# A change to a kernel

A Trainium2 kernel in Tile. Each change is traced through the code before it is run; then its result is given, and at the end why.

## The inputs

From the reference program:

~~~python
D_MODEL = 1024
BATCH = 1
SEQ = 512
DEPTH = 1
DEC_BATCH = 8
DEC_SEQ = 1
PAST_LEN = 4096
PAGE_SIZE = 128
HEAD_DIM = 64
D_MIX = D_MODEL
C_CONV = D_MIX // 2
D_ATT = D_MIX - C_CONV
N_HEADS = D_ATT // HEAD_DIM
N_KV_HEADS = 2
GRP = N_HEADS // N_KV_HEADS
KV_W = N_KV_HEADS * HEAD_DIM
CONV_W = 31
CMP_LEN = 32
CMP_STRIDE = 16
N_SUB = CMP_LEN // CMP_STRIDE
CMP_HID = 2 * HEAD_DIM
SEL_BLK = 64
TOPK = 16
WINDOW = 512
ROT_DIM = HEAD_DIM // 4
ROPE_THETA = 500000.0
D_FF = 2816
N_IN = 2 * C_CONV + D_ATT + 6 * KV_W + 3 * N_HEADS
QBLK = 64
NEG_INF = -1e30
FORCE_BONUS = 1e4
EPS = 1e-6
kernel_name = 'hybrid_conformer_conv_nsa_macaron_step'
_first_inputs = setup_inputs
_narrow_inputs = setup_inputs
~~~

The reference program's inputs, by name, type and shape:

~~~text
x_prompt: float32 [1, 512, 1024]
x_sample: float32 [8, 1, 1024]
cache_k_cmp: float32 [1, 320, 128, 2, 64]
cache_v_cmp: float32 [1, 320, 128, 2, 64]
cache_k_sel: float32 [1, 320, 128, 2, 64]
cache_v_sel: float32 [1, 320, 128, 2, 64]
state_k_win: float32 [1, 8, 512, 2, 64]
state_v_win: float32 [1, 8, 512, 2, 64]
state_conv: float32 [1, 8, 30, 512]
page_table: int32 [8, 32]
ffn1_norm: float32 [1, 1024]
ffn1_w_in: float32 [1, 1024, 5632]
ffn1_w_out: float32 [1, 2816, 1024]
mix_norm: float32 [1, 1024]
w_in: float32 [1, 1024, 2328]
conv_w: float32 [1, 31, 512]
conv_b: float32 [1, 512]
conv_ln_g: float32 [1, 512]
conv_ln_b: float32 [1, 512]
q_norm: float32 [1, 64]
k_cmp_norm: float32 [1, 64]
k_sel_norm: float32 [1, 64]
k_win_norm: float32 [1, 64]
cmp_k_pos: float32 [1, 32, 64]
cmp_k_w1: float32 [1, 32, 64, 128]
cmp_k_w2: float32 [1, 128, 64]
cmp_v_pos: float32 [1, 32, 64]
cmp_v_w1: float32 [1, 32, 64, 128]
cmp_v_w2: float32 [1, 128, 64]
out_norm_conv: float32 [1, 512]
out_norm_attn: float32 [1, 512]
w_out: float32 [1, 1024, 1024]
ffn2_norm: float32 [1, 1024]
ffn2_w_in: float32 [1, 1024, 5632]
ffn2_w_out: float32 [1, 2816, 1024]
final_norm: float32 [1, 1024]
~~~

## The kernel

This version passes the check below. Parts that the changes do not touch are left out, as marked.

~~~python
from contextlib import ExitStack
import numpy as np
import concourse.bass as bass
import concourse.tile as tile
from concourse import mybir
from concourse._compat import with_exitstack
F32 = mybir.dt.float32
F32R = mybir.dt.float32r
BF16 = mybir.dt.bfloat16
I32 = mybir.dt.int32
AF = mybir.ActivationFunctionType
ALU = mybir.AluOpType
AX = mybir.AxisListType
D, DFF, KD, NF = 1024, 2816, 8, 22
T, TP, TS, TH = 520, 512, 8, 260
NB = 8
EPS = 1e-6
GROUPS = ((0, 8), (8, 7), (15, 7))
WCAP = 2240
TABLES = (AF.Exp, AF.Silu, AF.Sigmoid, AF.Sqrt)
from functools import partial
BIAS = -.5
MG = 3
LT = .15
TB = 0.0
# ... lines 26 to 33 stand in the diff
TR = 0.0
PG = 8
NT = 2
def _constants():
    p = np.arange(128)
    items = {}
    def rot(pos):
        half = 8
        inv = np.float32(500000.0) ** (-(np.arange(half, dtype=np.float32) * np.float32(2.0) / np.float32(16)))
        ang = pos.astype(np.float32)[..., None] * inv.astype(np.float32)
        c, s = np.cos(ang).astype(np.float32), np.sin(ang).astype(np.float32)
        return np.concatenate([c, c], -1), np.concatenate([-s, s], -1)
    items["ident"] = np.eye(128)
    items["ones"] = np.ones((128, 128))
    pos = np.stack([tt * 128 + p if tt < 4 else np.full(128, 4096) for tt in range(5)], 1)
    c, s = rot(pos)
    items["cc"], items["ss"] = c, s
    c, s = rot(np.stack([(nt * 128 + p) * 16 + 31 for nt in range(2)], 1))
    items["ccc"], items["ssc"] = c, s
    n = np.arange(32)
    ok = (n[None, None, :] * 16 + 31 <= (np.arange(4) * 128)[None, :, None] + p[:, None, None]) & (n < 31)
    items["mc01"] = ok[:, 0].astype(np.float32)
    cs, st = np.arange(256)[:, None] * 16, np.arange(64)[None, :] * 64
    ov = np.clip(np.minimum(cs + 32, st + 64) - np.maximum(cs, st), 0, None) / 32.0
    items["ov"] = ov.reshape(2, 128, 64).transpose(1, 0, 2)
    items["bo"] = (p[:, None] // 4 == p[None, :] // 8) & (p[:, None] < 64)
    items["bo128"] = p[:, None] // 8 == np.arange(16)[None, :]
    items["e8"] = (np.arange(64)[None, :] // 8 == p[:, None])
    items["gm"] = np.repeat((p[:, None] % 8 == np.arange(8)[None, :])[:, :, None], 3, 2)
    i = (p % 8)[:, None] * 8 + np.arange(8)[None, :]
    items["tri"] = np.arange(64)[None, None, :] < i[:, :, None]
    items["iom"] = (p % 8)[:, None] == np.arange(8)[None, :]
    items["bonus"] = np.tile(np.where((np.arange(64) == 0) | (np.arange(64) == 63), 1e4, 0.0), (128, 1))
    items["iota15"] = np.tile(np.arange(15), (128, 1))
    items["blko"] = np.tile((np.arange(8) % 2) * 8, (128, 1))
    items["pmod8"] = (p % 8)[:, None]
    items["m4"] = 32 * ((p % 32)[:, None] // 8 == np.arange(4)[None, :])
    items["coff"] = ((p % 8) * 4 + p // 32)[:, None]
    items["diag"] = np.where(p[None, :] > p[:, None], -1e30, 0.0)
    items["mcadd"] = np.where(ok, 0.0, -1e30)
    cols, off = [], {}
    o = 0
    for k, v in items.items():
        v = np.asarray(v, np.float32)
        off[k] = (o, v.shape[1:])
        v = v.reshape(128, -1)
        o += v.shape[1]
        cols.append(v)
    off["_c16"] = off["diag"][0]
    return np.ascontiguousarray(np.concatenate(cols, 1)), off
class Clock:
    LAT = {"PE": 0.0, "DVE": 0.08, "ACT": 0.03, "POOL": 0.08}
    def __init__(self):
        self.free = {k: 0.0 for k in self.LAT}
        self.cur, self.last, self.table = 0.0, None, None
    def op(self, kind, cost):
        if self.last is not None:
            self.cur += self.LAT[kind] if self.last == kind else LT
        self.cur = self.free[kind] = max(self.cur, self.free[kind]) + cost
        self.last = kind
    def at(self, t):
        self.cur, self.last = t, None
class Engine:
    def __init__(self, eng, kind, clock):
        self.eng, self.kind, self.clock = eng, kind, clock
    def __getattr__(self, name):
        fn = getattr(self.eng, name)
        def call(*a, **k):
            r = fn(*a, **k)
            self.clock.op(self.kind, self.cost(name, a, k))
            return r
        return call
    def cost(self, name, a, k):
        out = k["out"] if "out" in k else a[0]
        n = int(np.prod(out.shape[1:]))
        if self.kind == "PE":
            if name == "transpose":
                return 0.11
            if a[1].dtype == F32:
                return max(0.107 if a[1].shape[-1] <= 16 else 0.214, n / 600.0)
# ... lines 114 to 174 left out
def tile_step(ctx: ExitStack, tc: tile.TileContext, I, O, off):
    nc = tc.nc
    clock = Clock()
    PE, DVE, ACT, POOL = [Engine(e, k, clock) for e, k in (
        (nc.tensor, "PE"), (nc.vector, "DVE"), (nc.scalar, "ACT"), (nc.gpsimd, "POOL"))]
# ... lines 180 to 184 left out
    def new(tag, shape, dt=F32, name=None, bufs=None):
        kw = {"bufs": bufs} if bufs else {}
        return sb.tile([128] + list(shape), dt, name=name or tag, tag=tag, **kw)
# ... lines 188 to 207 left out
    def bc(ap, dim, n):
        a = ap.unsqueeze(dim)
        s = list(a.shape)
# ... lines 211 to 248 left out
    raws = {}
    seqs = [(kv, b) for kv in "kv" for b in range(NB)]
    def gather(i):
        kv, b = seqs[i]
        raw = new(("A1", "A4")[i % 2], [8, 512], F32, "craw")
        for c in range(8):
            POOL.indirect_dma_start(
                out=raw[:, c, :], out_offset=None, in_=ctab[kv],
                in_offset=bass.IndirectOffsetOnAxis(ap=idxc[:, b * 8 + c:b * 8 + c + 1], axis=0))
        raws[i] = raw
# ... lines 259 to 345 left out
    def w_split(upto):
        while wst["s"] <= min(upto, len(specs) - 1):
# ... lines 348 to 351 left out
            if c in pool_low:
                acp(h[:, :n], x[:, :n])
                POOL.tensor_tensor(l[:, :n], x[:, :n], f(h[:, :n]), op=ALU.subtract)
# ... lines 355 to 373 left out
    def x_load(t_):
        x_ = new(("WH", "WL")[t_ % 2], [WCAP], F32, "xtok", 2)
        SP.dma_start(x_[:, :1024], I["x_prompt"][0, t_ * 128:(t_ + 1) * 128, :])
        xt.append(x_)
        if t_ == 3:
            x_ = new("B0", [1024], F32, "xtok")
            SP.dma_start(x_[:8], I["x_sample"][:, 0, :])
            xt.append(x_)
    def x_trans(k):
        pb = bank(2, 3)
        for t_ in range(4):
            PE.transpose(pb[:, t_ * 128:(t_ + 1) * 128], xt[t_][:, k * 128:(k + 1) * 128], ident)
        acp(X[:, k, :512], pb)
        if k == 7:
            p1 = bank(4, 5)
            for k in range(8):
                PE.transpose(p1[:, k * 8:k * 8 + 8], xt[4][:8, k * 128:(k + 1) * 128], ident[:8, :8])
            cp(X[:, :, 512:], p1[:, :64].rearrange("p (k b) -> p k b", k=8))
    def cols_a():
        p0 = bank(4, 5)
        for j in range(2):
            PE.transpose(p0[:, 16 * j:16 + 16 * j], perow[:16, j, :], ident[:16, :16])
        cp(pecol.rearrange("p a b -> p (a b)"), p0[:, :32])
    def cols_b():
        p0 = bank(4, 5)
        PE.transpose(p0[:, :44], grow[:44], ident[:44, :44])
        PE.transpose(p0[:, 64:64 + 124], cwrow[:124], ident[:124, :124])
        cp(gcol, p0[:, :44])
        cp(cwcol.rearrange("p a b -> p (a b)"), p0[:, 64:64 + 124])
    def more_consts():
        SP.dma_start(cf[:, i1:i2], I["consts"][:, i1:i2])
        for j, nm in enumerate(("q_norm", "k_sel_norm", "k_win_norm", "k_cmp_norm")):
            SP.dma_start(gq[:, j, :], I[nm].to_broadcast([128, 64]))
    def bf_consts():
        c16t = tmp([256])
        SP.dma_start(c16t, I["consts"][:, c16:c16 + 256])
        cp(identb, ident)
        cp(diagb, c16t[:, :128])
        cp(mcaddb.rearrange("p a b -> p (a b)"), c16t[:, 128:])
    w1h, w1l = {}, {}
    def w1_split(kv, i_, part=None):
        if kv not in w1h:
            if kv == "k":
                w1h[kv], w1l[kv] = new("A2a", [16, 128], F32R, "w1h"), new("A2b", [16, 128], F32R, "w1l")
            else:
                t = new("A3", [2, 16, 128], F32R, "w1hl")
                w1h[kv], w1l[kv] = t[:, 0], t[:, 1]
        p = slice(i_ % 2 * 8 + i_ // 2 * 2, i_ % 2 * 8 + i_ // 2 * 2 + 2)
        if part != 1:
            acp(w1h[kv][:, p], w1r[kv][:, p])
        if part != 0:
            tt(w1l[kv][:, p], w1r[kv][:, p], f(w1h[kv][:, p]), ALU.subtract)
    def w1_bias(kv):
        j = "kv".index(kv)
        pb = bank(4, 5)
        for q in range(16):
            mm(pb[:1, :128], pecol[:, j, q:q + 1], w1r[kv][:, q, :], q == 0, q == 15)
        hrow = new("et", [128], F32, "hrow", 2)
        acp(hrow[:1], pb[:1, :128])
        pb = bank(4, 5)
        PE.transpose(pb[:, :1], hrow[:1, :128], ident[:1, :1])
        acp(hb[:, j:j + 1], pb[:, :1])
    d1, d2 = new("D1", [4, 2, 258], F32R, "hl"), new("D2", [4, 2, 258], F32R, "hl2")
    hls = [(d[:, 2 * i], d[:, 2 * i + 1]) for d in (d1, d2) for i in range(2)]
    for d in (d1, d2):
        DVE.memset(f(d)[:, :, :, 256:258], 0.0)
    kcr = new("D0", [2, NB, 128], F32, "kcr")
    vcs = new("B1", [2, NB, 128], F32, "vcs")
    vsp = dr.tile([128, 2, NB, 128], F32, name="vsp", tag="vsp")
    hl_i = [0]
    def cmp_second(sv, kv, dst, b, *tags):
        pb = bank(*tags or (4, 5))
        for g in range(2):
            for nt in range(2):
                o = (nt * 2 + g) * 64
                mm(pb[:, o:o + 64], sv[:, g * 256 + nt * 128:g * 256 + nt * 128 + 128], w2[:, "kv".index(kv), :],
                   True, True)
        acp(dst[:, :, b, :], pb[:, :256].rearrange("p (a c) -> p a c", a=2))
    soft = []
    def compress():
        steps = [(i, kt) for i in range(len(seqs)) for kt in range(8)]
        tts, bufs = {}, {}
        def stage_t(n):
            if n >= len(steps):
                return
            i, kt = steps[n]
            if kt == 0 and i + 1 < len(seqs):
                gather(i + 1)
            raw = raws[i].rearrange("p c (s g h j) -> p s h g c j", s=4, g=2, h=2)
            t_ = tmp([2, 256])
            DVE.transpose(t_.rearrange("p g (c i) -> p g c i", c=8), raw[:, kt // 2, kt % 2])
            bufs[n] = hls[n % 4]
            acp(bufs[n][0][:, :, :256], t_)
            tts[n] = t_
        def stage_l(n):
            if n < len(steps):
                H, L = bufs[n]
                tt(L[:, :, :256], tts.pop(n), f(H[:, :, :256]), ALU.subtract)
        at = {4: [more_consts], 5: [cols_b], 9: [bf_consts]}
        at[20] = [lambda: w1r.__setitem__("v", load_w1("v", "raw"))]
        for q in range(8):
            at[29 + 4 * q] = [lambda q=q: w1_split("v", q, 0)]
            at[31 + 4 * q] = [lambda q=q: w1_split("v", q, 1)]
        for q in range(4):
            at.setdefault(44 + q, []).append(lambda q=q: x_load(q))
        at.setdefault(42, []).append(lambda: w1_bias("v"))
        for k in range(8):
            at.setdefault(56 + k, []).append(lambda k=k: x_trans(k))
            at.setdefault(64 + 3 * k, []).append(lambda k=k: xp_sq(k))
            at.setdefault(96 + 4 * k if k < 4 else 110 + 2 * k, []).append(lambda k=k: xp_scale(k))
            at.setdefault(97 + 4 * k if k < 4 else 111 + 2 * k, []).append(lambda k=k: xp_low(k))
        for q in range(4):
            at.setdefault(87 + 2 * q, []).append(lambda q=q: xp_norm(q))
        at.setdefault(96, []).append(lambda: w_dma(1))
        at.setdefault(U0, []).append(u_start)
        for i_ in range(8):
            at.setdefault(US + UD * i_, []).append(u_more)
        cols_a()
        for q in range(8):
            w1_split("k", q)
        w1_bias("k")
        stage_t(0)
        stage_l(0)
        stage_t(1)
        pend, ph = None, None
        for n, (i, kt) in enumerate(steps):
            kv, b = seqs[i]
            j = "kv".index(kv)
            stage_t(n + 2)
            stage_l(n + 1)
            if kt == 0:
                ph = bank(0, 1)
            H, L = bufs.pop(n)
            for m in range(2):
                q = m * 8 + kt
                mm3(ph, (w1h[kv][:, q, :], w1l[kv][:, q, :]), (H[:, :, m:m + 256], L[:, :, m:m + 256]),
                    kt == 0 and m == 0, kt == 7 and m == 1)
            if kt == 1 and pend:
                cmp_second(*pend)
                pend = None
            if kt == 7:
                sv = tmp([512])
                ACT.activation(sv, ph, AF.Silu, bias=hb[:, j:j + 1])
                pend = (sv, kv, kcr if kv == "k" else vcs, b)
            for x_ in at.get(n, ()):
                x_()
        def last():
            cmp_second(*pend, 5)
            SP.dma_start(vsp, vcs)
        soft.append(last)
    U1, X1 = [], {}
    def g1(k):
        o = g_off["ffn1_norm"] + k
        return gcol[:, o:o + 1]
    def xp_scale(k):
        if k == 0:
            X1["h"] = rows("A2", 8, F32R, "xh")
            X1["l"] = Rows([new("B0", [4, T], F32R, "xl"), None])
        if k == 4:
            X1["l"].tiles[1] = new("A1", [8, T], F32R, "xl")
        t = X1["t"] = tmp([T])
        tt(t, X[:, k], R["r0"], ALU.mult)
        acp(X1["h"][:, k], t, scale=g1(k))
    def xp_low(k):
        DVE.scalar_tensor_tensor(X1["l"][:, k], X1["t"], g1(k), f(X1["h"][:, k]), op0=ALU.mult, op1=ALU.subtract)
    def u_start():
        U1.append(Units(0, KINDS1))
    def u_more():
        U1[0].more()
        U1[0].lows()
    def xp_sq(k):
# ... lines 545 to 547 left out
        else:
            sq = tmp([T])
            ACT.activation(sq, X[:, k], AF.Square)
            POOL.tensor_tensor(R["acc"], R["acc"], sq, op=ALU.add)
# ... lines 552 to 557 left out
    R = {}
# ... lines 559 to 581 left out
        r = new("r", [T])
        norm_root(r, src, n)
        for h in range(2):
            DVE.reciprocal(r[:, h * TH:(h + 1) * TH], r[:, h * TH:(h + 1) * TH])
        return r
    HALF = (slice(0, TH), slice(TH, T))
    later = []
    def flush(keep=0):
        while len(later) > keep:
            later.pop(0)()
    def proj_pair(hv, lv, xh, xl, h):
        out = []
        for s_ in range(2):
            pb = bank(0, 1, 2, 3)
            for k in range(8):
                mm3(pb[:, :TH], (hv[:, k, s_], lv[:, k, s_]), (xh[:, k, HALF[h]], xl[:, k, HALF[h]]),
                    k == 0, k == 7)
            out.append(pb[:, :TH])
        return out
    def glu_view(w):
        return [t[:, :2048].rearrange("p (k h e) -> p k h e", k=8, h=2) for t in w]
    class Units:
        def __init__(self, c0, kinds):
            self.c, self.list, self.pp, self.hl, self.low = c0, [], 0, {}, []
            self.pf, self.n, self.kind, self.credit = PF if c0 else 8, {}, {}, 0.0
            for (j0, n), ks in zip(GROUPS, kinds):
                for j in range(n + 4):
                    self.n[c0] = 2048 if j < n else n * 256
                    self.kind[c0] = ks[j] if j < n else "O"
                    self.list += [(c0, q) for q in range(7 if self.kind[c0] == "S" else 4)]
                    c0 += 1
            m = len(self.list)
            self.left = [min(2, m - i_) for i_ in range(0, m, 2)]
        def source(self, c, q):
            if self.kind[c] != "S":
                m = min(512, self.n[c] - q * 512)
                return wraw[c][:, q * 512:q * 512 + m]
            v = wraw[c][:, :2048].rearrange("p (k h e) -> p k h e", k=8, h=2)
            b11, b12, b21, b22 = v[:, 0:4, 0], v[:, 0:4, 1], v[:, 4:8, 0], v[:, 4:8, 1]
            if q == 1:
                tt(b11, b12, b11, ALU.subtract)
                self.t2 = tmp([4, 128])
                tt(self.t2, b22, b11, ALU.subtract)
            if q == 2:
                tt(b12, b22, b12, ALU.subtract)
            if q == 5:
                tt(b21, b21, self.t2, ALU.subtract)
            return (b11, self.t2 if q else None, b12, b11, b21, b21, b22)[q]
        def more(self):
            i_ = self.pp
            if i_ >= len(self.list) or (i_ % 2 == 0 and i_ >= 8 and self.left[i_ // 2 - 4]):
                return False
            c, q = self.list[i_]
            if c not in wraw:
                return False
            if i_ % 2 == 0:
                self.cur = new(("WH", "WL")[i_ // 2 % 2], [2, 2, 512], F32R, "wb", 2)
            x = self.source(c, q)
            h, l = [self.cur[:, i_ % 2, s_, :int(np.prod(x.shape[1:]))] for s_ in range(2)]
            if len(x.shape) == 3:
                h, l = [t.rearrange("p (k e) -> p k e", k=4) for t in (h, l)]
            acp(h, x)
            if i_ < self.pf:
                POOL.tensor_tensor(l, x, f(h), op=ALU.subtract)
            else:
                self.low.append((l, x, h))
            self.hl[c, q] = h, l, i_ // 2
            if q == (6 if self.kind[c] == "S" else 3):
                self.low.append(c)
            self.pp += 1
            return True
        def pace(self, rate):
            self.credit = min(self.credit + rate, 2.5)
            self.lows()
            while self.credit >= 1 and self.more():
                self.credit -= 1
                if self.credit >= 1:
                    self.lows()
        def need(self, c, q):
            while (c, q) not in self.hl:
                self.lows()
                assert self.more()
                self.credit -= 1
        def lows(self):
            while self.low:
                x_ = self.low.pop(0)
                if isinstance(x_, int):
                    wraw.pop(x_)
                    w_dma(x_ + 2)
                else:
                    l, x, h = x_
                    tt(l, x, f(h), ALU.subtract)
        def parts(self, c, k, o, n=128):
            return [t[:, k % 2 * 256 + o:k % 2 * 256 + o + n] for t in self.hl[c, k // 2][:2]]
        def used(self, c, q):
            self.left[self.hl.pop((c, q))[2]] -= 1
    class Sums:
        def __init__(self, s12, s34, blocks=None, b21=None):
            self.s = [(t[0].rearrange("p k (a t) -> p k a t", a=2), t[1].rearrange("p k (a t) -> p k a t", a=2))
                      for t in (s12, s34)]
            self.b, self.b21 = blocks, b21
        def get(self, i_, kk):
            return [t[:, kk, i_ % 2] for t in self.s[i_ // 2]]
        def prep(self, kk, r, gname):
            gc = [gcol[:, g_off[gname] + kk + o:g_off[gname] + kk + o + 1] for o in (0, 4)]
            xs_, st = [], []
            def one():
                for o in (0, 1):
                    x_ = tmp([T])
                    DVE.scalar_tensor_tensor(x_, X[:, kk + 4 * o], gc[o], r, op0=ALU.mult, op1=ALU.mult)
                    xs_.append(x_)
            def two():
                a, b = xs_
                for i_ in range(2):
                    st.append(tmp([2, TH]))
                for o_, p_, q_, op in ((st[0][:, 0], a[:, HALF[1]], b[:, HALF[1]], ALU.add),
                                       (st[0][:, 1], None, a[:, HALF[0]], ALU.subtract),
                                       (st[1][:, 0], a[:, HALF[0]], a[:, HALF[1]], ALU.subtract),
                                       (st[1][:, 1], b[:, HALF[0]], None, ALU.subtract)):
                    POOL.tensor_tensor(o_, st[0][:, 0] if p_ is None else p_, st[0][:, 1] if q_ is None else q_, op=op)
# ... lines 702 to 717 stand in the diff
            DVE.scalar_tensor_tensor(x_, X[:, kk, HALF[1]], gc, r[:, HALF[1]], op0=ALU.mult, op1=ALU.mult)
            h, l = self.b21
            acp(h[:, kk], x_)
            tt(l[:, kk], x_, f(h[:, kk]), ALU.subtract)
    def ffn(U, xh, xl, normed, make, gname, bg, next_prep, g_tiles, tail=None, out=(), last=None):
        c, q_ = U.c, 0
        plan = {}
        r = R["r0"] if normed else new("r", [T])
        SX = None
        def put(at, *fs):
            plan.setdefault(at, []).extend(fs)
        def step(work, kind):
            nonlocal q_
            U.pace(RATE[kind])
            work()
            for x_ in plan.pop(q_, ()):
                x_()
            q_ += 1
        def recip(i_):
            DVE.reciprocal(r[:, i_ * 130:i_ * 130 + 130], r[:, i_ * 130:i_ * 130 + 130])
        if not normed:
            put(0, lambda: norm_root(r, R["acc"], D, (6, 7)), partial(recip, 0), partial(recip, 1))
            put(1, partial(recip, 2), partial(recip, 3))
        while soft:
            put(0, soft.pop(0))
        def sums():
            nonlocal SX
# ... lines 745 to 752 stand in the diff
            if un or SX is None or not SX.b:
                return xh[:, k, HALF[h]], xl[:, k, HALF[h]]
            return [t[:, k % 4] for t in (SX.b21 if (h, k // 4) == (1, 0) else SX.b[h + k // 4])]
        def evac(o, j, g, un):
            for h in range(2):
                t = tmp([2, TH])
                def gate(t=t, pa=o[0, h], h=h):
                    if un:
                        tt(t[:, 0], pa, r[:, HALF[h]], ALU.mult)
                        pa = t[:, 0]
                    ACT.activation(t[:, 0], pa, AF.Silu)
                def value(t=t, pb=o[1, h], h=h, g=g[h][0]):
                    if un:
                        tt(t[:, 1], pb, r[:, HALF[h]], ALU.mult)
                        pb = t[:, 1]
                    tt(t[:, 1], pb, t[:, 0], ALU.mult)
                    acp(g, t[:, 1])
                def low(t=t, g=g[h][0], l=g[h][1]):
                    tt(l, t[:, 1], f(g), ALU.subtract)
                put(q_ + h, gate, value)
                put(q_ + h + 1, low)
        def plain(c, j, bk, G):
            un = not normed and SX is None or U.c + 3 >= c and not normed
            o = {(s_, h): bk[s_ * 2 + h] for s_ in range(2) for h in range(2)}
            for q in range(4):
                def prods():
                    U.need(c, q)
                    for k in (2 * q, 2 * q + 1):
                        for s_ in range(2):
                            w_ = U.parts(c, k, s_ * 128)
                            for h in range(2):
                                mm3(o[s_, h], w_, inp(k, h, un), k == 0, k == 7)
                step(prods, "P")
                U.used(c, q)
            evac(o, j, [G(j, h) for h in range(2)], un)
        def seven(c, j, bk, G):
            p_, q2, r_, s_ = bk
            u, ta, tb = tmp([2, TH]), tmp([2, TH]), tmp([2, TH])
            ga, gb = G(j, 0), G(j, 1)
            def a(h, kh):
                return lambda kk: inp(kh * 4 + kk, h, False)
            def s(i_):
                return lambda kk: SX.get(i_ - 1, kk)
            s0 = q_
            put(s0 + 1, lambda: acp(u[:, 0], p_))
            put(s0 + 2, lambda: tt(u[:, 0], q2, u[:, 0], ALU.add))
            put(s0 + 3, lambda: tt(u[:, 1], r_, u[:, 0], ALU.add))
            put(s0 + 4, lambda: tt(tb[:, 1], s_, u[:, 1], ALU.add))
            put(s0 + 5, lambda: ACT.activation(ta[:, 0], p_, AF.Silu))
            put(s0 + 6, lambda: tt(tb[:, 0], r_, u[:, 0], ALU.add),
                lambda: ACT.activation(tb[:, 0], tb[:, 0], AF.Silu))
            put(s0 + 7, lambda: tt(ta[:, 1], s_, u[:, 0], ALU.add), lambda: tt(ta[:, 1], ta[:, 1], ta[:, 0], ALU.mult),
                lambda: acp(ga[0], ta[:, 1]), lambda: tt(tb[:, 1], tb[:, 1], tb[:, 0], ALU.mult),
                lambda: acp(gb[0], tb[:, 1]))
            put(s0 + 8, lambda: tt(ga[1], ta[:, 1], f(ga[0]), ALU.subtract),
                lambda: tt(gb[1], tb[:, 1], f(gb[0]), ALU.subtract))
            for q, (o, x_, first, end) in enumerate((
                    (p_, a(0, 0), True, False), (q2, s(2), True, True), (r_, s(3), True, False),
                    (s_, s(1), True, False), (p_, a(0, 1), False, True), (r_, a(1, 1), False, True),
                    (s_, s(4), False, True))):
                def prods():
                    U.need(c, q)
                    h_, l_ = U.hl[c, q][:2]
                    w2_ = [t if len(t.shape) == 3 else t.rearrange("p (k e) -> p k e", k=4) for t in (h_, l_)]
                    for kk in range(4):
                        mm3(o, (w2_[0][:, kk], w2_[1][:, kk]), x_(kk), first and kk == 0, kk == 3)
                step(prods, "S")
                U.used(c, q)
        for gi, (j0, n) in enumerate(GROUPS):
            G = g_tiles(n)
            for j in range(n):
                o_ = (j + (0 if n == 8 else 1)) % 2 * 4
                bk = [ps.tile([128, 512], F32, name="pb", tag="b%d" % (o_ + s_))[:, :TH] for s_ in range(4)]
                if U.kind[c] == "S":
                    if SX.b21 is None and SX.b:
                        SX.b21 = make(True)
                        for kk in range(4):
                            put(q_ + 6 * kk + 1, partial(SX.rest, kk, r, gname))
                    seven(c, j, bk, G)
                else:
# ... lines 833 to 853 left out
            for i_ in range(4):
                put(q_ + i_ // 2, partial(add, po4[i_], i_ // 2, i_ % 2))
                if gi == 2 and tail:
                    put(q_ + i_ // 2, partial(tail, i_ // 2, i_ % 2))
# ... lines 858 to 860 left out
            for d2 in range(1, 4):
                end = tail and gi == 2 and d2 == 3
                for i_ in range(4):
# ... lines 864 to 873 left out
                    if late:
                        put(q_ + 1, partial(add, po, dt, h))
# ... lines 876 to 890 left out
        U.lows()
    def either(o_, a, b, op):
        n = int(np.prod(o_.shape[1:]))
        fast = clock.free["DVE"] <= clock.free["POOL"] + 0.0012 * n
        (DVE if fast else POOL).tensor_tensor(o_, a, b, op=op)
    def small(n):
        return new("sm", [16], F32, "sm", 8)[:, :n]
    def head_norm_ops(src, dst, n, gain, cc, ss, np_=128, r=None, rr=None):
# ... lines 899 to 906 left out
        x_ = tmp([2, n, 16]) if n > 4 else R["rot"][:, :32 * n].rearrange("p (a n e) -> p a n e", a=2, n=n)
        a16, t16 = x_[:, 0], x_[:, 1]
# ... lines 909 to 937 left out
        for i_ in range(8):
# ... lines 939 to 955 left out
    for i_ in range(4):
# ... lines 957 to 1030 left out
    POOL.memset(Qall, 0.0)
# ... lines 1032 to 1122 left out
        for i_, a in enumerate(aps):
# ... lines 1124 to 1192 left out
    CV, KT = {}, {}
    def t_move():
        for b in range(0, 8, 2):
            if b < 4:
                acp(KTq[:, b:b + 2], KTc[:, b:b + 2])
            else:
                POOL.tensor_copy(KTq[:, b:b + 2], KTc[:, b:b + 2])
# ... lines 1200 to 1204 left out
    def tap_d(ct, w_):
        c_, x_ = CV["c"][:, ct, :512], u[:, ct, w_:w_ + 512]
        if w_ == 0:
            o = g_off["conv_b"] + ct
            DVE.tensor_scalar(c_, x_, cwcol[:, 0, ct:ct + 1], gcol[:, o:o + 1], op0=ALU.mult, op1=ALU.add)
        else:
            DVE.scalar_tensor_tensor(c_, x_, cwcol[:, w_, ct:ct + 1], c_, op0=ALU.mult, op1=ALU.add)
    def tap_p(ct, w_):
        c_, x_ = CV["c"][:, ct, :512], u[:, ct, w_:w_ + 512]
        if w_ == 0:
            o = g_off["conv_b"] + ct
            ACT.activation(c_, x_, AF.Identity, scale=cwcol[:, 0, ct:ct + 1], bias=gcol[:, o:o + 1])
# ... lines 1217 to 1222 left out
        acp(pr, x_, scale=cwcol[:, w_, ct:ct + 1])
        POOL.tensor_tensor(c_, c_, pr, op=ALU.add)
    def t_taps():
        while True:
# ... lines 1227 to 1233 left out
            for w_ in range(31):
                while True:
                    t0, fr = clock.cur, clock.free
                    td, tp = fr["DVE"], max(fr["ACT"], fr["POOL"] - 0.75)
# ... lines 1238 to 1259 left out
        for i_, _ in enumerate(s_cmp()):
# ... lines 1261 to 1305 left out
    def kv_eval(pb, c, t_, i_):
# ... lines 1307 to 1325 left out
        for i_, _ in enumerate(head_norm_ops(src, kn, 2, gq[:, c, :], cc[:, t_], ss[:, t_], np_, rc)):
# ... lines 1327 to 1332 left out
        kk = tmp([2, 2, 2, 64], F32R)
        for g in range(2):
            acp(kk[:, g, 0], bc(kn[:, g], 1, 2))
        yield
        for g in range(2):
            tt(kk[:, g, 1], bc(kn[:, g], 1, 2), f(kk[:, g, 0]), ALU.subtract)
        yield clock.cur + MG
        pt = bank(7) if c == 2 else bank(6, 7)
        for g in range(2):
            for hl in range(2):
                o_ = (g * 2 + hl) * 128
                PE.transpose(pt[:, o_:o_ + 128], f(kk[:, g, hl]).rearrange("p a d -> p (a d)"), ident)
# ... lines 1345 to 1348 left out
    def pc_first(kv):
# ... lines 1350 to 1353 left out
        for m in range(2):
            for kt in range(8):
                n = 32 - m
                mm(hv[:, :, :n], w1p[kv][:, m * 8 + kt, :], t_[:, kt, :, m:m + n],
                   m == 0 and kt == 0, m == 1 and kt == 7)
# ... lines 1359 to 1367 left out
        for i_, kv in enumerate("kv"):
# ... lines 1369 to 1383 left out
        for i_, _ in enumerate(hn):
# ... lines 1385 to 1443 left out
    def sgather(i_):
        kv, b = ("k", i_) if i_ < 8 else ("v", i_ - 8)
        t_ = new(("WH", "WL")[i_ % 2], [2048], F32, "sg", 2)
        for g in range(2):
            POOL.indirect_dma_start(
# ... lines 1449 to 1459 left out
    def s_merge(b):
        t_ = sg["k", b]
        POOL.tensor_copy(t_[:120, 0, :, 64:128], t_[:120, 1, :, 64:128])
# ... lines 1463 to 1627 left out
        for i_, s_ in enumerate(srcs):
# ... lines 1629 to 1643 left out
    def t_sample():
# ... lines 1645 to 1650 left out
        for b in range(NB + 1):
            if b < NB:
                yield (("win", b),)
                pt = sbank()
                for kt in range(4):
                    PE.transpose(pt[:, kt * 128:kt * 128 + 128], wbuf(b)[:, kt * 128:kt * 128 + 128], ident)
# ... lines 1657 to 1678 left out
        def win_rest():
            yield from s_softmax([sw[:64, :512]], Ps, 2)
            pb = sbank()
            for kt in range(4):
                PE.transpose(pb[:, kt * 64:kt * 64 + 64], Ps[:64, kt * 128:kt * 128 + 128], ident[:64, :64])
# ... lines 1684 to 1730 left out
        for b in range(NB):
            yield (("win", b + 8),)
            for g in range(2):
                for kt in range(4):
                    pv(b, g, PTw[:, kt], wbuf(b + 8)[:, kt * 128 + g * 64:kt * 128 + g * 64 + 64])
# ... lines 1736 to 1816 left out
    def blocks(i_):
        qt, h0 = seq_[i_]
        return [(br, j, kt) for br in range(2) for j in range(PER[qt]) for kt in range(qt + 1)]
    def a_trans(i_, part):
# ... lines 1821 to 1825 left out
        for k, (br, j, kt) in enumerate(bl[part * n:part * n + n]):
            o = j * nk + kt * 128
            PE.transpose(pt[:, k * 128:k * 128 + 128], P_[:, br, o:o + 128], ident)
        acp(PT_[:, part * n:part * n + n].rearrange("p a k -> p (a k)"), pt[:, :n * 128])
    def a_pv(i_):
# ... lines 1831 to 1836 left out
        for k, (br, j, kt) in enumerate(blocks(i_)):
            mm(O4[:, br, j0 + j], PT_[:, k], Vp[:, kt, br, g * 64:g * 64 + 64], j0 == 0 and k == 0, False)
# ... lines 1839 to 1886 left out
    U2 = Units(c_ffn2, KINDS2)
    def t_units():
        for i_ in range(4):
            U2.more()
            U2.lows()
            yield
    def t_wout():
# ... lines 1894 to 1899 left out
        def conv_part(po, dt, h):
            pc_ = tmp([TH])
            tt(pc_, po, mixs["r"][:, HALF[h]], ALU.mult)
            if XP >> dt & 1:
                POOL.tensor_tensor(X[:, dt, HALF[h]], pc_, X[:, dt, HALF[h]], op=ALU.add)
# ... lines 1905 to 1955 left out
        for i_ in range(NS):
# ... lines 1957 to 1964 left out
    for i_ in (-2, -1):
# ... lines 1966 to 1968 left out
    for i_ in range(2):
        th.mark(("win", i_))
    for i_ in range(2, 6):
# ... lines 1972 to 1974 left out
        for i_ in range(2, 4):
# ... lines 1976 to 1979 left out
    for x_ in (t_gath, t_cmp, t_sample, t_ln, t_out, t_wout):
        spawn(x_(), t0)
# ... lines 1982 to 2067 left out
def kernel(**inputs):
# ... lines 2069 to 2073 left out
    for name, a in list(inputs.items()) + [("consts", consts)]:
# ... lines 2075 to 2083 left out
~~~

## The check

Each version is built for the chip and then run in the instruction-level simulator with its race detector on. The run must end, and the outputs must be finite and agree with the reference within bounds. A version can fail by a data race, a semaphore race, a deadlock, NaN or inf, wrong values, a read of memory that it has not written, or a refusal by the build. The simulator fills memory that was never written with NaN and refuses most reads of bytes that still belong to an earlier tile. Tile gives a tile its slot at its first write; tiles of one tag take their slots in the order in which the code first writes them, while other ready work may be reordered; a deadlock over slots is found when the kernel is built.

## Change 1, to the kernel above

~~~diff
--- before.py
+++ after.py
@@ -26,8 +26,8 @@
 TW = .05
 LA = 6
 PF = 2
-KINDS1 = "PPPSSPSS", "SSPSSPS", "SSPSSPS"
-KINDS2 = "PPPPSSSS", "SSPSSPS", "SSPSSPS"
+KINDS1 = "PPPSSSSS", "SSSPSSS", "SSSPSSS"
+KINDS2 = "PPPPSSSS", "SSSPSSS", "SSSPSSS"
 RATE = {"S": .9, "P": 1.5, "O": 1.25}
 XP = 0
 U0, US, UD = 113, 115, 1
@@ -702,16 +702,17 @@
                 if self.b:
                     for i_, s_ in enumerate((a[:, HALF[0]], b[:, HALF[0]], b[:, HALF[1]])):
                         acp(self.b[i_][0][:, kk], s_)
+            def three():
                 for i_ in range(2):
                     acp(self.s[i_][0][:, kk], st[i_])
-            def three():
                 if self.b:
                     a, b = xs_
                     for i_, s_ in enumerate((a[:, HALF[0]], b[:, HALF[0]], b[:, HALF[1]])):
                         tt(self.b[i_][1][:, kk], s_, f(self.b[i_][0][:, kk]), ALU.subtract)
+            def four():
                 for i_ in range(2):
                     tt(self.s[i_][1][:, kk], st[i_], f(self.s[i_][0][:, kk]), ALU.subtract)
-            return one, two, three
+            return one, two, three, four
         def rest(self, kk, r, gname):
             gc = gcol[:, g_off[gname] + kk:g_off[gname] + kk + 1]
             x_ = tmp([TH])
@@ -745,8 +746,8 @@
             SX = make()
         put(1 if normed else 2, sums)
         for kk in range(4):
-            for i_ in range(3):
-                put((1 if normed else 3) + 3 * kk + i_ - (kk > 2 and normed),
+            for i_ in range(4):
+                put(((1, 3, 6, 8) if normed else (3, 6, 9, 12))[kk] + i_,
                     lambda kk=kk, i_=i_: parts_.setdefault(kk, SX.prep(kk, r, gname))[i_]())
         parts_ = {}
         def inp(k, h, un):
~~~

### Trace

1. Hunks.
 - `KINDS1` and `KINDS2` are re-spelled. In `KINDS1`, group 0 goes from 4 to 5 S chunks, and groups 1 and 2 go from 5 to 6. `KINDS2` changes only in groups 1 and 2. `RATE` is untouched. This moves `wb` units (tags WH/WL), weight transforms and PSUM banks b0..b7.
 - `prep` is split: `three` now does the high copies of sums and the low parts of blocks, and `four` does the low parts of sums. Tiles involved are `st`, `xs_`, `self.s` and `self.b`.
 - The schedule becomes (1,3,6,8)+i or (3,6,9,12)+i for i in 0..3.

2. Are the sums complete before the first S chunk? Normed: three P chunks take steps 0..11, and kk=3 uses 8..11. `x_()` runs in `step` before `q_ += 1`, so part four lands before step 12. Unnormed: four P chunks take 0..15, and kk=3 uses 12..15. `sums` is put first at step 1 or 2, so `SX` exists. Closed.

3. Does the split break a name or its order? `xs_` and `st` are closure lists. `three` writes `self.s[..][0]` and `four` reads it one step later; `self.b[..][0]` is written in `two` and read in `three`. The operands are SBUF tiles on ACT and DVE. The low readers depend on no later `tmp`. Closed.

4. Unit counts. The new `KINDS1` total is 17*7+5*4+48 = 187, which is odd; `min(2, m - i_)` gives the last pair 1. Each string still has 8, 7, 7 letters.

5. Does the lead of units suffice? `more()` appends `(l, x, h)` to `self.low` once `i_ >= self.pf`; from there on only `lows()` emits the write of `l`. `pace` calls `lows()` first, then `more()`, and again only if `self.credit >= 1`. `need` calls `lows()` before `more()`, never after. So the last unit made in a step has no written `l` during that step's products. Each product step therefore needs its units from before, or a flush after them.

6. Run of `KINDS1`, group 0. Eight units exist from `u_more`. An even pp needs pp-6 units used.
 - P steps: pp goes 10 at step 2, 12 at step 4, up to 18 at step 10.
 - S steps at .9: 20 at step 12, 22 at 14, 24 at 16, 25 at step 18 with credit .9. Then one unit per step, skipping steps 28 and 38.
 - After step 46: pp 51, credit .1. O chunks start at unit 47.

7. O chunks. Lines 833 to 853 and 864 to 873 are partly left out. The printed loop `for d2 in range(1, 4)` with `for i_ in range(4)` and `add, po, dt, h` shows one output bank per inner trip. Such a bank sums all n rows, so its first trip needs q 0..3 of the chunk. The first O chunk is taken as one unit per step.
 - Steps 47..50 bring pp to 56, so the second chunk (51..54) is ready.
 - At step 55 pp is 58 and unit 58 is needed. Credit is 2.5 after blocking, so `more()` leaves 1.5 and `lows()` follows. Good.
 - Step 59 is the same. Step 63 leaves pp 68, credit .5.

8. Group 1, "SSSPSSS". The excess pp-step after pace is 5 at step 63.
 - S to step 83: skips at 69 and 79 leave 3, credit .5.
 - P steps 84..87 make 2,1,2,1: excess 5, credit .5.
 - S steps 88..108: skips at 93 and 103 leave 3, so pp 111, credit .4. If rounding makes a credit of 1.0 fall short, the unit moves one step and the later counts stay the same.
 - O base 109: step 109 gives 112 (.65), 110 gives 113 (.9), 111 gives 115 (.15), 112 gives 116 (.4).
 - Step 113 starts chunk units 113..116. Pace: credit 1.65, `lows()`, then `more()` makes unit 116, credit .65. No second `lows()`. `need` finds `(c, 3)` in `hl` and does nothing.
 - The product with k=6 reads `l` of unit 116 before its `tt` is emitted.

9. Does the old string show the same under this model? Old group 0 ends at unit 44 with pp 50. Group 1 enters with excess 6, two P chunks restore 4, and unit base 103 is met with excess near 6. Its second O chunk finds its units made and flushed. The model agrees with the passing version, and the shortage comes from the new strings.

10. What does that read meet? The slot is a fresh `wb` tile of a reused tag; `acp(h, x)` wrote only the `h` part. The `l` bytes belong to an earlier tile or were never written. No dependency can be drawn to a write traced later.

11. Group 2 repeats the string and would be equally thin. `prep` and the space used bring no earlier fault. Ranked first is the unwritten low half in group 1's O chunks, fixed by the trace order on every schedule. The remaining doubt is the left-out O loop, which could flush on its own. Forecast: a read of unwritten or stale bytes.

Verdict before the run: it reads memory that it has not written, or goes out of bounds (chance of passing: 27 in 100).

### Result

The version read memory that it had not written, or went out of bounds.

~~~text
RuntimeError: Attempt to read data for sbuf tensor wb_4822 (id: 394) accessed memory that's potentially conflicting with
  - wb_4656 (line 187, id: 387)
~~~

## Trying a fix

Step 8 of the trace found this fault: `need` sees `(c, 3)` in `hl` although its low subtraction still waits in `self.low`. The refused read is of `wb_4822` (id 394), whose unwritten bytes still belong to `wb_4656` (id 387, line 187). `need` has to flush it.

~~~diff
--- before.py
+++ after.py
@@ -663,4 +663,6 @@
                 assert self.more()
                 self.credit -= 1
+            if any(not isinstance(x_, int) and x_[0] is self.hl[c, q][1] for x_ in self.low):
+                self.lows()
         def lows(self):
             while self.low:
~~~

`need` now emits the pending subtraction of the requested unit before its product, also when `need` made that unit itself. The queue keeps its order, so a raw chunk is popped only after its last subtraction. Units already flushed cause no extra call, and no tile is added. What remains is the left-out output loop, which likely calls `need`, and the longer life of `st` among the `tmp` buffers. Chance of passing: 77 in 100.

The patched version passed the check.

The patch cures the fault: the run confirms that the subtraction traced before the product satisfies the check, though nothing ran on a chip. It gives up only the queue's delay, as `lows()` flushes all that waits. "`need` has to flush it" is too strong: a final `self.lows()` in `pace` should also serve for a unit that `pace` made, as in step 8, but it would flush at every step and leave a unit that `need` made unflushed (not run). The forecast guessed that the left-out output loop calls `need`, and the patch can act there only if it does, which the printed lines do not show but the passing run supports; its fear for `st` did not come true.

## Why change 1 failed

The rule is program order, from the code: a read waits only for writes traced before it, so `l` needs its `tt` emitted ahead of the product. Before the change, the P steps between the S steps restored the lead, and the newest unit was flushed by a later step's `pace` before it was needed.

On a chip. The product would also multiply by stale low weights: the read is traced first, so nothing makes it wait for the write (not run).

The trace in hindsight. The forecast was right, and by the real cause. Step 5 found the missing flush; steps 6 to 8 found where it bites. Recounted: `pp` 51 with credit .1 after step 46, 68 after 63, 86 after 83, 92 after 87, 111 after 108, and .65 after unit 116. Step 5 overstates one point: where credit of 1 or more remains after `more()`, `pace` does flush the unit just made, even if it is the last of the step. The figure "near 6" in step 9 depends on where it is counted: the old strings have `pp` 109 after step 102, which is 6 units beyond base 103 and 7 by step 8's count of `pp` less step after `pace`. Steps 7 to 9 rest on an assumed O loop, since those lines are partly left out. The results settle that doubt in kind: the missing flush was real, and the patched version passes, though no run names the unit. Group 2's like shortage, mentioned in step 11, is likely covered by the same flush, if the left-out loop calls `need` there too.

To carry over. When a change alters the rate or order at which prepared operands are consumed, recount the producer's lead at each phase boundary, and check that every part of the newest unit, deferred writes included, is emitted before its first read.
